# A change to a kernel

A Trainium2 kernel in raw Bass. Each change is traced through the code before it is run; then its result is given, and at the end why.

## The inputs

From the reference program:

~~~python
D_MODEL = 1024
BATCH = 1
SEQ = 512
DEPTH = 1
CHUNK = 64
Q_BLOCK = 128
PLE_DIM = 256
D_MIX = D_MODEL
D_ATTN = D_MIX // 2
D_CONV = D_MIX - D_ATTN
N_HEADS_A = 4
HEAD_DIM_V = D_ATTN // N_HEADS_A
HEAD_DIM_QK = HEAD_DIM_V // 2
CONV_WIDTH = 3
N_IN_PARTS = 8
D_IN = 4 * D_ATTN + 4 * D_CONV
EPS = 1e-6
SUBLN_EPS = 1e-5
DEPTH_2 = 2
N_MIXERS = 2
FOURIER_GROUPS = 4
FOURIER_GROUP_DIM = D_MODEL // FOURIER_GROUPS
RET_HEADS = 4
RET_QK_DIM = D_MODEL // RET_HEADS
RET_V_DIM = 2 * RET_QK_DIM
RET_CHUNK = 128
ROPE_BASE = 10000.0
D_FF = -(-8 * D_MODEL // (3 * 256)) * 256
_drawn_inputs = setup_inputs
def setup_inputs(seed=0):
    out = dict(first_inputs(seed))
    for name, value in second_inputs(seed + 1).items():
        if name != "x":
            out[name + "_2"] = value
    return out
def setup_inputs(seed=0):
    import zlib
    import numpy as np
    out = dict(_drawn_inputs(seed))
    spreads = {}
    factors = {'lambda_k1': 4.164,
     'lambda_q2': 4.39,
     'subln_gain': 6.354,
     'post_norm_gain': 4.275,
     'ple_norm_gain': 7.597,
     'b_ada_2': 5.312,
     'norm_mix_g_2': 44.333,
     'norm_ffn_g_2': 8.0,
     'final_norm_g_2': 8.049,
     'b_ada_final_2': 4.289}
    for name, (base, spread) in spreads.items():
        noise = np.random.default_rng([zlib.crc32(name.encode()), seed]).standard_normal(out[name].shape)
        drawn = base * np.exp(spread * noise) if base else spread * noise
        out[name] = __import__('jax').numpy.asarray(drawn.astype(out[name].dtype))
    for name, factor in factors.items():
        out[name] = (out[name] * factor).astype(out[name].dtype)
    return out
~~~

## The kernel

This version passes the check below. Parts that the changes do not touch are left out, as marked.

~~~python
import concourse.bass as bass
from concourse import mybir
from contextlib import ExitStack
P = 128
S = 512
D = 1024
KD = D // P
NH = 4
FF = 2816
FT = FF // P
NF = S // 2 + 2
HALF = (12, FT - 12)
TB = S // P
RING = 4
# ... lines 15 to 43 left out
CH = {}
_c = 0
for _name, _n in (("body", 8 * NH), ("out", 8), ("ple", 2), ("gate", 8), ("dft1", 1), ("dft2", 2), ("fout", 8),
# ... lines 47 to 49 left out
    CH[_name] = _c
# ... lines 51 to 55 left out
for _name, _n in (("body", 8 * NH), ("out", 8), ("ple", 8), ("gate", 8), ("dft1", 8), ("dft2", 8), ("fout", 8),
# ... lines 57 to 63 left out
for _t in range(_c):
    BANK.append(_t % RING)
for _t in range(TI["out"], TI["up0a"]):
    BANK[_t] = (0, 1, 2, 5, 6, 3, 4)[(_t - TI["out"]) % 7]
for _name, _order in (("fout", (4, 3, 0, 1, 2, 5, 6, 4)), ("down0a", (4, 5, 0, 1, 2, 3, 4, 5)), ("down0b", (4, 5, 0, 1, 2, 3, 4, 5)),
# ... lines 69 to 97 left out
def build(nc, W, ADA, XT, PT, COLS, DIST, ROPE, DECAY, OUT):
# ... lines 99 to 101 left out
    with ctx:
        def sb(name, shape, dt=fp32):
            return ctx.enter_context(nc.sbuf_tensor(name, shape, dt))
        def sem(name):
            return ctx.enter_context(nc.semaphore(name))
        w_raw = sb("w_raw", [P, RING, 1024])
        w_hi = sb("w_hi", [P, RING, 1024], f32r)
        w_lo = sb("w_lo", [P, RING, 1024], f32r)
# ... lines 110 to 179 left out
        edge_hi, edge_lo = (b[:, 10, 0:EVEN] for b in (b_hi, b_lo))
        def edge_rows(buf, m):
            return buf[:, 1 + 2 * (m // 4), m % 4 * P:(m % 4 + 1) * P]
        def fout_blocks(n, odd):
            slot = w_raw[:, (CH["fout"] + n) % RING, :]
            if n < 3:
                return slot[:, odd * S:(odd + 1) * S]
            return slot.rearrange("p (b two j) -> p b two j", two=2, j=P)[:, :, odd, :]
        GG, Y = area(0, 4), area(4, 4)
        COS, SIN = area(8), area(9)
        DEC = scr[:, 10 * S:10 * S + 896]
        RT = area(12, 4)
        VR = area(16, 2)
        raw_in = [sem(f"raw_in{s}") for s in range(RING)]
        whi = sem("whi")
        wlo = sem("wlo")
        w_used = sem("w_used")
        ada_in = [sem(f"ada_in{s}") for s in range(ADA_RING)]
        ada_sum, ada_folded = sem("ada_sum"), sem("ada_folded")
        ada_moved, ada_made = sem("ada_moved"), sem("ada_made")
        x_in = [sem(f"x_in{m}") for m in range(KD)]
        first_in, first_hi, rest_in, start_hi = sem("first_in"), sem("first_hi"), sem("rest_in"), sem("start_hi")
        cols_in, p_in, dist_in, rope_in, dec_in = (
            sem(n) for n in ("cols_in", "p_in", "dist_in", "rope_in", "dec_in"))
        const = sem("const")
        link_s = sem("dve_link")
        tile_ready, raw_ready, z_ready = sem("tile_ready"), sem("raw_ready"), sem("z_ready")
        pre_sum = sem("pre_sum")
        bank_read = [sem(f"bank_read{b}") for b in range(7)]
        aux_ready, aux_free = sem("aux_ready"), sem("aux_free")
        sq_ready, sq_added, r_ready = sem("sq_ready"), sem("sq_added"), sem("r_ready")
        res_done = sem("res_done")
        h_ready, h_hi, a_ready = sem("h_ready"), sem("h_hi"), sem("a_ready")
        lam_in, lam_e = sem("lam_in"), sem("lam_e")
        qk_scaled, qk_high = sem("qk_scaled"), sem("qk_high")
        za_t, sc_ready, sc_read, nm_ready, ex_ready, w_ready = (
            sem(n) for n in ("za_t", "sc_ready", "sc_read", "nm_ready", "ex_ready", "w_ready"))
        o_sum_hi, o_sum_lo = sem("o_sum_hi"), sem("o_sum_lo")
        v_hi, wt_hi, pv_ready, o_copied, o_sq, o_r, o_out, mix_hi, mix_ready = (
            sem(n) for n in ("v_hi", "wt_hi", "pv_ready", "o_copied", "o_sq", "o_r", "o_out", "mix_hi",
                             "mix_ready"))
        zc_t, cv_out = sem("zc_t"), sem("cv_out")
        y_sum, y_rest, sum_hi, sum_lo = (sem(n) for n in ("y_sum", "y_rest", "sum_hi", "sum_lo"))
        p_hi, p_ready = sem("p_hi"), sem("p_ready")
        x_new, xg_hi, xg_ready, e_ready = (sem(n) for n in ("x_new", "xg_hi", "xg_ready", "e_ready"))
        gt_s, xh, xl, shift_hi, shift_ready = (
# ... lines 226 to 233 stand in the diff
            sem(n) for n in ("half_h", "half_hi", "half_a", "half_scaled", "half_done", "fin"))
        hid_t, hid_hi, hid_ready = (sem(n) for n in ("hid_t", "hid_hi", "hid_ready"))
        signs, mid_ready, z_mirrored, z_sum, sine_done = (
            sem(n) for n in ("signs", "mid_ready", "z_mirrored", "z_sum", "sine_done"))
        x_scaled, x_done = sem("x_scaled"), sem("x_done")
        rot, rot_hi, rot_ready, v_mean, vv_hi, v_ready, gg_t, pd, pd_hi, y_sq, y_qs, y_r, y_f, y_hi, y_ready = (
            sem(n) for n in ("rot", "rot_hi", "rot_ready", "v_mean", "vv_hi", "v_ready", "gg_t", "pd", "pd_hi",
                             "y_sq", "y_qs", "y_r", "y_f", "y_hi", "y_ready"))
        out_done, e_ln, post_ln = sem("out_done"), sem("e_ln"), sem("post_ln")
        block = ctx.enter_context(nc.Block())
        def key_rows(buf):
            return buf[:, 9:12, :].rearrange("p k s -> p (k s)")
        def query_block(buf, b):
            rows = key_rows(buf).rearrange("p (s q) -> p s q", q=3 * P)
            return rows[:, 0:b + 1, b * P:(b + 1) * P] if b < 3 else rows[:, 1:4, 0:P]
        def key_row(s):
            return slice(7 * P, 8 * P) if s == 3 else slice(S * s, S * s + S - P * s)
        def score_at(b):
            return slice(P, 3 * P) if b == 1 else slice(0, (b + 1) * P)
        NORMS = dict(pre=0, post=1, ple=2, four=3, ffn0=4, rnorm=5, ffn1=6, final=7)
        def col(name, n=0, k=1):
            return cols[:, COL[name] + n:COL[name] + n + k]
        def added(v):
            return (0, 6, 13)[v]
        FRONT, BACK = slice(0, HT), slice(HT, S)
        front_tile = {4: TI["fout"] + 1, 6: TI["retout"], 7: TI["down1b"] + 2}
        def front_of(v, m):
            n = SPLIT[v].index(m)
            return banks[:, BANK[front_tile[v] + n] if v in front_tile else 6, FRONT]
        def back_of(t):
            return banks[:, BANK[t], BACK]
        def embedding_square(m):
            return banks[:, BANK[TI["ple"] + 6 + m % 2], :] if m else sqsum[:, :]
        def residual_made(eng, v, m):
            eng.wait_ge(res_done, (KD - 1) * (v - 4) + m)
        def wait_tile(eng, at, t):
            eng.wait_ge(tile_ready, at("tile", t + 1 - TI["out"]))
        def wait_raw(eng, at, t):
            eng.wait_ge(raw_ready, at("tile", t + 1))
        def read_out(ins, t):
            ins.then_inc(bank_read[BANK[t]], 1)
        def wait_read(eng, at, t):
            eng.wait_ge(bank_read[BANK[t]], at("bank", TURN[t] + 1))
        flat = At()
        @block.sync
        def _(sp):
            def load_w(at, c, first=False):
                if not first:
                    sp.wait_ge(wlo, at.pieces(c - RING + 1))
                r = c + min(max(c - CH["dft2"], 0), 2)
                src = W[r] if at.i is None else W[bass.ds(at("chunk", r), 1), :, :].rearrange("a p n -> (a p) n")
                sp.dma_start(w_raw[:, c % RING, :], src).then_inc(raw_in[c % RING], 16)
# ... lines 286 to 291 left out
            def load(at, k):
                load_w(at, pos[0], at.i is None and pos[0] < RING)
# ... lines 294 to 314 left out
            sp.dma_start(w_raw[:, 0, HT * 2:], W[0][:, HT * 2:]).then_inc(raw_in[0], 16)
# ... lines 316 to 327 left out
            assert pos == [CH["ple"] + 4, 5 * KD]
            until(CH["dft2"])
# ... lines 330 to 332 left out
            sp.wait_ge(edge_zero, 1)
            r0, step = CH["fout"] + 2, P // NH
            for g in range(NH - 1):
                sp.dma_start(EDGE_W[step * g:step * g + 1, 0:S], W[r0 + g][0:1, S:2 * S]).then_inc(edge_in, 16)
            pairs = W[r0 + NH - 1][0:1, :].rearrange("o (m two j) -> o m two j", two=2, j=P)
            sp.dma_start(EDGE_W[step * (NH - 1):step * (NH - 1) + 1, 0:S].rearrange("o (m j) -> o m j", j=P),
                         pairs[:, :, 1, :]).then_inc(edge_in, 16)
            for m in range(NH, KD):
                pairs = W[r0 + m][0:1, :].rearrange("o (g two j) -> o g two j", two=2, j=P)
                for g in range(NH):
                    sp.dma_start(EDGE_W[step * g:step * g + 1, m * P:(m + 1) * P],
                                 pairs[:, g, 1, :]).then_inc(edge_in, 16)
            until(CH["up0a"] + 10)
            turns(7 * KD // 4, 4, 1)
            until(CH["up1a"] + 10)
            turns(2 * KD // 4, 4, 1)
            until(N_LOAD)
            assert pos == [N_LOAD, N_ADA * KD], pos
            for done, count, part, first, last in ((half_done, 2, FRONT, 0, 2), (half_done, 4, FRONT, 2, 4),
                                                   (half_done, 6, FRONT, 4, 6), (fin, 2, FRONT, 6, 8),
                                                   (x_done, 2, BACK, 0, 2),
                                                   (x_done, 4, BACK, 2, 4), (fin, 4, BACK, 5, 7),
                                                   (fin, 5, BACK, 7, 8)):
                sp.wait_ge(done, count)
                sp.dma_start(OUT[:, first:last, part], X[:, first:last, part]).then_inc(out_done, 16)
            sp.wait_ge(out_done, 9 * 16)
        @block.gpsimd
        def _(pool):
            def lo_part(at, c, first=False):
                pool.wait_ge(whi, at("chunk", c + 1))
                for q in range(QUARTERS):
                    part = slice(q * QW, (q + 1) * QW)
                    pool.tensor_tensor(w_lo[:, c % RING, part], w_raw[:, c % RING, part],
                                       w_hi[:, c % RING, part].bitcast(fp32), ALU.subtract).then_inc(wlo, 1)
            for c in range(2):
                for q in range(QUARTERS):
                    if q % 2 == 0:
                        pool.wait_ge(*((whi, c + 1) if q else (first_hi if c else start_hi, 1)))
                    part = slice(q * QW, (q + 1) * QW)
                    pool.tensor_tensor(w_lo[:, c, part], w_raw[:, c, part], w_hi[:, c, part].bitcast(fp32),
                                       ALU.subtract).then_inc(wlo, 1)
            for c in range(2, 4):
                lo_part(flat, c)
            def lo_parts(first, last):
                n = (last - first) // 4
                with pool.Fori(0, n) as i:
                    at = At(i, chunk=4)
                    for s in range(4):
                        lo_part(at, first + s)
                for c in range(first + 4 * n, last):
                    lo_part(flat, c)
# ... lines 384 to 400 stand in the diff
            act.dma_start(cols[:, early_cols], COLS[:, early_cols]).then_inc(cols_in, 16)
            def split_w(at, c, first=False, free=False):
                if c >= N_LOAD:
                    return
                if at.i is None and 0 <= c - CH["fout"] < KD:
                    act.wait_ge(w_sum, c - CH["fout"] + 1)
                else:
                    act.wait_ge(raw_in[c % RING], at("slot", 16 * (c // RING + 1)))
                if not first and not free:
                    act.wait_ge(w_used, at("chunk", c - RING + 1))
                act.activation(w_hi[:, c % RING, :], w_raw[:, c % RING, :], ACT.Copy).then_inc(whi, 1)
            def square(at, v, m, src):
                if m >= 3:
                    act.wait_ge(sq_added, added(v) + m - 2)
                dst = sqsum[:, :] if m == 0 else sq[:, m % 2, :]
                act.activation(dst, src, ACT.Square).then_inc(sq_ready, 1)
            def rsqrt(u, n, eps, done, at=flat):
                act.preload_act_table_set("natural_log_exp_and_others")
                act.wait_ge(aux_ready, at("aux", u + 1))
                act.activation(rinv[:, :], aux, ACT.Ln, bias=eps, scale=1.0 / n).then_inc(aux_free, 1)
                act.wait_ge(aux_free, at("aux", u + 1))
                act.activation(rinv[:, :], rinv[:, :], ACT.Exp, scale=-0.5).then_inc(done, 1)
            def vector(g):
                return lambda m: mod[:, KD * g + m:KD * g + m + 1]
            def ada_move(g, at=flat):
                _, part, quads = turned_home(g)
                quads = quads.rearrange("p (f b) -> p f b", b=4)
                act.wait_ge(ada_folded, at("vector", g + 2))
                for b in range(4):
                    for q in range(4):
                        ins = act.activation(quads[32 * q:32 * q + 32, :, b], part[32 * b:32 * b + 32, q:32:4], ACT.Copy)
                ins.then_inc(ada_moved, 1)
            def split_squares(v):
                for n, m in enumerate(SPLIT[v]):
                    act.wait_ge(half_read, SPLIT_AT[v] + n + 1)
                    if v == 4:
                        wait_read(act, flat, front_tile[v] + n)
                    act.activation(front_of(v, m), X[:, m, FRONT], ACT.Square).then_inc(half_sq, 1)
            def back_square(v, t0, m):
                residual_made(act, v, m)
                dst = sq[:, 1, BACK] if (v, m) == (7, KD - 1) else back_of(t0 + m)
                act.activation(dst, X[:, m, BACK], ACT.Square).then_inc(sq_ready, 1)
            def front_rsqrt(v):
                act.wait_ge(half_stats, v - 3)
                act.activation(rinv[:, FRONT], aux[:, FRONT], ACT.Ln, bias=eps6, scale=1.0 / D).then_inc(half_ln, 1)
                act.wait_ge(half_ln, v - 3)
                act.activation(rinv[:, FRONT], rinv[:, FRONT], ACT.Exp, scale=-0.5).then_inc(half_r, 1)
# ... lines 448 to 488 left out
            def halves(c):
                if c:
                    act.activation(w_hi[:, c, 0:HT * 2], w_raw[:, c, 0:HT * 2], ACT.Copy).then_inc(first_hi, 1)
                act.wait_ge(raw_in[c], 16)
                act.activation(w_hi[:, c, HT * 2:], w_raw[:, c, HT * 2:], ACT.Copy).then_inc(whi, 1)
            for m in range(KD):
# ... lines 495 to 499 left out
                if m == 2:
                    act.wait_ge(raw_in[1], 16)
# ... lines 502 to 519 left out
            t0, c0 = TI["body"], CH["body"]
# ... lines 521 to 575 left out
            c0, t0 = CH["out"], TI["out"]
# ... lines 577 to 606 left out
            for m in range(KD):
# ... lines 608 to 610 left out
                if m == 1:
                    split_w(flat, CH["ple"] + 4)
                if 4 <= m < 7:
                    split_w(flat, CH["ple"] + m + 1)
# ... lines 615 to 618 left out
            c0, t0 = CH["gate"], TI["gate"]
# ... lines 620 to 644 left out
            for n in range(8):
                if n not in (0, 1, 3, 7):
                    split_w(flat, c0 + n + 4)
                if n == 0:
                    sum_high()
                    act.activation(alternating[:, 0:NF - 2:2], ones[0:1, 0:P], ACT.Copy)
                    act.activation(alternating[:, 1:NF - 2:2], ones[0:1, 0:P], ACT.Copy, scale=-1.0)
                    act.activation(alternating[:, NF - 2:NF], ones[0:1, 0:2], ACT.Copy).then_inc(signs, 1)
                if n == 1:
                    act.activation(shift_hl[:, :, 0], mod[:, 0:KD], ACT.Copy, scale=float(S)).then_inc(shift_hi, 1)
                    act.preload_act_table_set("natural_log_exp_and_others")
                    act.wait_ge(aux_ready, AUX["ple"] + 1)
                    act.activation(rinv[:, :], aux, ACT.Ln, bias=eps6, scale=1.0 / D).then_inc(e_ln, 1)
                    act.wait_ge(e_ln, 1)
                    act.activation(aux, rinv[:, :], ACT.Exp, scale=-0.5).then_inc(r_ready, 1)
                if n == 3:
                    for m in range(4):
                        gate_tile(m)
                        if m == 0:
                            split_w(flat, c0 + n + 4)
                    for m in range(3):
                        gate_post(m)
                if n > 3:
                    gate_tile(n)
                    gate_post(n - 1)
            gate_post(KD - 1)
            act.preload_act_table_set("natural_log_exp_and_others")
            act.wait_ge(aux_ready, AUX["four"] + 1)
            act.activation(rcol[:, :], aux[:, 0:TB], ACT.Ln, bias=eps6, scale=1.0 / D).then_inc(aux_free, 1)
            act.wait_ge(aux_free, AUX["four"] + 1)
            act.activation(rcol[:, :], rcol[:, :], ACT.Exp, scale=-0.5).then_inc(r_ready, 1)
            act.wait_ge(r_ready, NORMS["four"] + 1)
            c0, t1 = CH["dft1"], TI["dft1"]
            def mirrored(g):
                wait_tile(act, flat, t1 + 2 * g + 1)
                src, dst = banks[:, BANK[t1 + 2 * g + 1], :], FM[:, g % 2, :]
                act.activation(dst[:, 2 * P:S], src[:, 2 * P:S], ACT.Identity, bias=zero, scale=rcol[:, 3:4])
                if g == 0:
                    act.wait_ge(mid_ready, 1)
                act.activation(dst[:, 0:2 * P], src[:, 0:2 * P], ACT.Identity, bias=zero, scale=r_mid)
                act.activation(half_hi_row[0:1, 2 * P * g:2 * P * g + P + 1], src[0:1, 0:P + 1], ACT.Identity,
                               bias=zero[0:1], scale=rcol[0:1, 2:3]).then_inc(z_mirrored, 1)
            def sums_hi(g):
                act.wait_ge(z_sum, g + 1)
                act.activation(a_hi[:, 2 * g, :], banks[:, BANK[t1 + 2 * g], :], ACT.Copy).then_inc(z_hi, 1)
            mirrored(0)
            for g in range(1, NH):
                mirrored(g)
                sums_hi(g - 1)
            split_w(flat, c0 + 3)
            sums_hi(NH - 1)
            c0, t0 = CH["dft2"], TI["dft2"]
            def sine_high(g):
                act.wait_ge(sine_done, g + 1)
                act.activation(b_hi[:, 2 * g + 1, 0:2 * P], banks[:, BANK[t0 + 2 * g], 0:2 * P], ACT.Identity,
                               scale=but0, bias=zero).then_inc(sine_hi, 1)
            def cosine_high(g):
                act.wait_ge(cos_fixed, g + 1)
                act.activation(b_hi[:, 2 * g, 0:EVEN], banks[:, BANK[t0 + 2 * g + 1], 0:EVEN],
                               ACT.Copy).then_inc(cos_hi, 1)
            sine_high(0)
            act.wait_ge(aux_free, AUX["fshift"] + 1)
            for g in range(NH):
                step = P // NH
                ins = act.activation(shift_edge[step * g:step * g + 1, :], corr[0:1, NH + g:NH + g + 1], ACT.Copy)
            ins.then_inc(edge_shift, 1)
            cosine_high(0)
            sine_high(1)
            split_w(flat, c0 + 3, free=True)
            cosine_high(1)
            sine_high(2)
            cosine_high(2)
            sine_high(3)
            act.wait_ge(edge_fixed, 1)
            step = P // NH * (NH - 1) + 1
            act.activation(edge_hi[0:step, :], aux[0:step, 0:EVEN], ACT.Copy).then_inc(edge_hi_made, 1)
            split_w(flat, c0 + 4)
            cosine_high(3)
            act.wait_ge(edge_in, 16 * (NH + NH * NH))
            act.activation(a_hi[:, 1, :], EDGE_W[:, 0:S], ACT.Copy)
            act.activation(a_hi[:, 3, :], EDGE_W[:, S:2 * S], ACT.Copy).then_inc(edge_w_hi, 1)
            split_w(flat, c0 + 5)
            c0, t0 = CH["fout"], TI["fout"]
            act.preload_act_table_set("natural_log_exp_and_others")
            split_w(flat, c0 + 4)
            split_w(flat, c0 + 5)
            ada_move(4)
            residual_squares(4, t0, (0, 1))
            split_w(flat, c0 + 6)
            residual_squares(4, t0, (2,))
            split_w(flat, c0 + 7)
            residual_squares(4, t0, (3, 4))
            split_w(flat, c0 + 8)
            residual_squares(4, t0, (5,))
            split_w(flat, c0 + 9)
            def up_body(at, c, t, j, g=None):
                for n in range(2):
                    if n == 1 and g is not None:
                        ada_move(g, at)
                    split_w(at, c + 2 * n + 4)
# ... lines 745 to 753 left out
            def swiglu(layer, v, t0):
                split_norm(4 + 2 * layer, 1 + 2 * layer, AUX[f"ffn{layer}"], t0, vector(6 * layer + 3),
                           CH[f"up{layer}a"])
                for part, n_hid in zip("ab", HALF):
                    c, t = CH[f"up{layer}{part}"], TI[f"up{layer}{part}"]
# ... lines 759 to 782 left out
                    c, t = CH[f"down{layer}{part}"], TI[f"down{layer}{part}"]
# ... lines 784 to 796 left out
            swiglu(0, 5, TI["fout"])
            act.dma_start(scr[:, 8 * S:10 * S], ROPE).then_inc(rope_in, 16)
            split_norm(5, 2, AUX["rnorm"], TI["down0b"], vector(6), CH["ret"])
# ... lines 800 to 857 left out
            keys_queries(flat, CH["ret"], TI["ret"])
            head(flat, CH["ret"] + 4, TI["ret"] + 4)
            c0, t0 = CH["retbody"], TI["retbody"]
# ... lines 861 to 867 left out
            c0, t0 = CH["retout"], TI["retout"]
# ... lines 869 to 892 left out
        def _(dve):
# ... lines 894 to 917 left out
                    dst, b = mod[:, KD * g:KD * g + KD], col("b_ada", KD * g, KD)
                else:
                    dst = mod_rows[:, bass.ds(at("eight", KD * (g + 1)), KD)]
                    b = cols[:, bass.ds(at("eight", COL["b_ada"] + KD * g), KD)]
                link(dve.tensor_reduce(ada_col, quads.rearrange("p (f b) -> p f b", b=4), AX.X, ALU.add), at)
                dve.tensor_tensor(dst, ada_col, b, ALU.add).then_inc(ada_made, 1)
            def ada_fold(g, at=flat):
                turned, part, _ = turned_home(g)
                dve.wait_ge(ada_sum, at("ada", KD * (g + 1)))
                link(dve.transpose(turned, ada_acc[:, :]), at)
                dve.tensor_reduce(part, turned.rearrange("p (j q) -> p j q", q=32), AX.X, ALU.add).then_inc(ada_folded, 1)
            def add_square(v, m):
                if m < 1:
                    return
                dve.wait_ge(sq_ready, 8 * v + m + 1)
                if m >= 2:
                    dve.wait_ge(sq_added, added(v) + m - 1)
                dve.tensor_tensor(sqsum[:, :], sqsum[:, :], sq[:, m % 2, :], ALU.add).then_inc(sq_added, 1)
            def add_sums(m, tokens, sums, gate):
                x = X[:, m, tokens]
                return dve.scalar_tensor_tensor(out=x, in0=banks[:, BANK[TI["fout"] + m], sums], scalar=gate[:, m:m + 1],
                                                in1=x, op0=ALU.mult, op1=ALU.add)
            g_plus, g_minus = mod[:, 2 * KD:3 * KD], gs[:, 0:KD]
            half = S // 2
            def fourier_front(m):
                wait_tile(dve, flat, TI["fout"] + m)
                link(add_sums(m, FRONT, slice(0, half), g_plus))
                return add_sums(m, slice(1, half), slice(half + 1, S), g_plus)
            def fourier_back(m):
                link(add_sums(m, BACK, slice(half, 0, -1), g_plus))
                return add_sums(m, slice(half + 1, S), slice(S - 1, half, -1), g_minus)
            def fourier_tile(m):
                t = TI["fout"] + m
                wait_tile(dve, flat, t)
                for ins in (add_sums(m, FRONT, slice(0, half), g_plus), add_sums(m, BACK, slice(half, 0, -1), g_plus)):
                    ins.then_inc(link_s, 1)
                dve.wait_ge(link_s, linked[0] + 1)
                add_sums(m, slice(1, half), slice(half + 1, S), g_plus)
                linked[0] += 2
                dve.wait_ge(link_s, linked[0])
                ins = add_sums(m, slice(half + 1, S), slice(S - 1, half, -1), g_minus)
                if m:
                    ins.then_inc(res_done, 1)
                else:
                    read_out(ins, t)
            def row_sums(n):
# ... lines 964 to 970 stand in the diff
            def front_tile_made(v, m, g):
                if v == 4:
                    fourier_front(m).then_inc(half_read, 1)
                    return
                dve.wait_ge(half_ready, SPLIT_AT[v] + SPLIT[v].index(m) + 1)
                dve.scalar_tensor_tensor(out=X[:, m, FRONT], in0=front_of(v, m),
                                         scalar=mod[:, KD * g + m:KD * g + m + 1], in1=X[:, m, FRONT],
                                         op0=ALU.mult, op1=ALU.add).then_inc(half_read, 1)
            def back_tile_made(v, t0, m, g):
                if v == 4:
                    fourier_back(m).then_inc(res_done, 1)
                    return
                wait_tile(dve, flat, t0 + m)
                dve.scalar_tensor_tensor(out=X[:, m, BACK], in0=back_of(t0 + m),
                                         scalar=mod[:, KD * g + m:KD * g + m + 1], in1=X[:, m, BACK],
                                         op0=ALU.mult, op1=ALU.add).then_inc(res_done, 1)
            def add_full(v, t0, m):
                dve.wait_ge(sq_ready, 8 * v + m + 1)
                wait_read(dve, flat, t0 + m - 1)
                read_out(dve.tensor_tensor(sqsum[:, :], sqsum[:, :], banks[:, BANK[t0 + m], :], ALU.add), t0 + m)
            def add_front(v, t0, m):
                n = SPLIT_AT[v] + SPLIT[v].index(m) + 1
                dve.wait_ge(half_sq, n)
                if m == SPLIT[v][0]:
                    wait_read(dve, flat, t0 + m - 1)
                else:
                    dve.wait_ge(half_sum, n - 1)
                dve.tensor_tensor(sqsum[:, FRONT], sqsum[:, FRONT], front_of(v, m), ALU.add).then_inc(half_sum, 1)
            def add_back(v, t0, m):
                dve.wait_ge(sq_ready, 8 * v + m + 1)
                wait_read(dve, flat, t0 + m - 1)
                read_out(dve.tensor_tensor(sqsum[:, BACK], sqsum[:, BACK], back_of(t0 + m), ALU.add), t0 + m)
            def front_end(v, t0, g):
                if v != 6:
                    add_full(v, t0, SPLIT[v][0] - 1)
                for m in SPLIT[v]:
                    front_tile_made(v, m, g)
                    if (v, m) == (6, SPLIT[6][0]):
                        add_full(v, t0, m - 1)
                    add_front(v, t0, m)
            def split_norm(name, v, a, shift, t0, g, gain_of):
                low, full = [half_h, half_hi, half_a], [h_ready, h_hi, a_ready]
                def mult(m, part):
                    base = KH * (a - 1) if part is FRONT else 8 * a
                    up, _, done = low if part is FRONT else full
                    if m >= 2:
# ... lines 1017 to 1019 left out
                def lo(m, part):
# ... lines 1021 to 1023 left out
                    dve.scalar_tensor_tensor(out=a_lo[:, m, part], in0=normed_of(m, part), scalar=shift(m),
                                             in1=a_hi[:, m, part].bitcast(fp32), op0=ALU.add,
                                             op1=ALU.subtract).then_inc(done, 1)
# ... lines 1027 to 1095 left out
            def raw_low(m):
                dve.wait_ge(h_hi, m + 1)
                dve.scalar_tensor_tensor(out=a_lo[:, m, :], in0=X[:, m, :], scalar=col("pre", m),
                                         in1=a_hi[:, m, :].bitcast(fp32), op0=ALU.mult,
                                         op1=ALU.subtract).then_inc(a_ready, 1)
# ... lines 1101 to 1119 left out
            link(dve.tensor_tensor(neglam, lamv[:, 1:2], lamv[:, 0:1], ALU.subtract))
# ... lines 1121 to 1152 left out
            def weights_lo(at, b):
# ... lines 1154 to 1156 left out
                ins = dve.tensor_tensor(query_block(b_lo, b), src, query_block(b_hi, b).bitcast(fp32), ALU.subtract)
                if b == 3:
                    last = key_row(3)
                    ins = dve.tensor_tensor(key_rows(b_lo)[:, last], aux[:, 3 * P:S],
                                            key_rows(b_hi)[:, last].bitcast(fp32), ALU.subtract)
# ... lines 1162 to 1172 left out
            with dve.Fori(0, NH) as i:
# ... lines 1174 to 1179 left out
                for n in range(2):
                    dve.wait_ge(qk_high, at("two", n + 1))
                    read_out(dve.tensor_tensor(qk_lo[n], banks[:, BANK[t0 + n], :], qk_hi[n].bitcast(fp32),
                                               ALU.subtract), t0 + n)
# ... lines 1184 to 1194 left out
                dve.tensor_tensor(b_lo[:, 8, :], aux, b_hi[:, 8, :].bitcast(fp32), ALU.subtract).then_inc(aux_free, 1)
# ... lines 1196 to 1232 left out
                dve.scalar_tensor_tensor(out=b_lo[:, bass.ds(i + 4, 1), :].rearrange("p a s -> p (a s)"),
                                         in0=tmp[:, 0, :], scalar=0.5,
                                         in1=b_hi[:, bass.ds(i + 4, 1), :].rearrange("p a s -> p (a s)").bitcast(fp32),
                                         op0=ALU.mult, op1=ALU.subtract).then_inc(mix_ready, 1)
                dve.wait_ge(o_sum_hi, at("one", 1))
                dve.tensor_tensor(b_lo[:, 8, :], sqsum[:, :], b_hi[:, 8, :].bitcast(fp32),
                                  ALU.subtract).then_inc(o_sum_lo, 1)
# ... lines 1240 to 1248 left out
                dve.tensor_tensor(b_lo[:, bass.ds(i, 1), :].rearrange("p a s -> p (a s)"), tmp[:, 0, :],
                                  b_hi[:, bass.ds(i, 1), :].rearrange("p a s -> p (a s)").bitcast(fp32),
                                  ALU.subtract).then_inc(mix_ready, 1)
# ... lines 1252 to 1257 left out
            for n in range(8):
# ... lines 1259 to 1266 left out
                if n == 2:
                    dve.wait_ge(p_hi, 1)
                    dve.tensor_tensor(b_lo[:, 8:10, :].rearrange("p k s -> p (k s)"), PV,
                                      b_hi[:, 8:10, :].rearrange("p k s -> p (k s)").bitcast(fp32),
                                      ALU.subtract).then_inc(p_ready, 1)
            t1 = TI["ple"]
            def xg_lo(m):
                dve.wait_ge(xg_hi, m + 1)
                dve.tensor_tensor(a_lo[:, m, :], X[:, m, :], a_hi[:, m, :].bitcast(fp32),
                                  ALU.subtract).then_inc(xg_ready, 1)
# ... lines 1277 to 1296 left out
            dve.tensor_tensor(b_lo[:, 10, :], sqsum[:, :], b_hi[:, 10, :].bitcast(fp32),
                              ALU.subtract).then_inc(sum_lo, 1)
# ... lines 1299 to 1309 left out
            dve.scalar_tensor_tensor(out=shift_hl[:, :, 1], in0=mod[:, 0:KD], scalar=float(S),
                                     in1=shift_hl[:, :, 0].bitcast(fp32), op0=ALU.mult,
                                     op1=ALU.subtract).then_inc(shift_ready, 1)
            def xg_low(m):
# ... lines 1314 to 1317 left out
                for n, src in enumerate((X[:, m, 0:MID], X[:, m, S - 1:MID - 1:-1])):
                    part = slice(MID, S) if n else slice(0, MID)
                    ins = dve.scalar_tensor_tensor(out=XL[:, m, part], in0=src, scalar=gs[:, KD + m:KD + m + 1],
                                                   in1=XH[:, m, part].bitcast(fp32), op0=ALU.mult, op1=ALU.subtract)
# ... lines 1322 to 1349 left out
            td = TI["dft1"]
            def token_pairs(g):
                dve.wait_ge(z_mirrored, g + 1)
                low, high = banks[:, BANK[td + 2 * g], :], banks[:, BANK[td + 2 * g + 1], :]
                for h in range(2):
                    for first, last, op in ((0, P + 1, ALU.add), (P + 1, 2 * P, ALU.subtract)):
                        part = slice(2 * P * h + first, 2 * P * h + last)
                        ins = dve.scalar_tensor_tensor(out=low[:, part], in0=low[:, part], scalar=rcol[:, h:h + 1],
                                                       in1=FM[:, g % 2, part], op0=ALU.mult, op1=op)
                ins.then_inc(z_sum, 1)
                row = slice(2 * P * g, 2 * P * g + P + 1)
                read_out(dve.scalar_tensor_tensor(out=half_lo_row[0:1, row], in0=high[0:1, 0:P + 1],
                                                  scalar=rcol[0:1, 2:3], in1=half_hi_row[0:1, row].bitcast(fp32),
                                                  op0=ALU.mult, op1=ALU.subtract), td + 2 * g + 1)
            def sums_lo(g):
                dve.wait_ge(z_hi, g + 1)
                read_out(dve.tensor_tensor(a_lo[:, 2 * g, :], banks[:, BANK[td + 2 * g], :],
                                           a_hi[:, 2 * g, :].bitcast(fp32), ALU.subtract), td + 2 * g)
            token_pairs(0)
            for g in range(1, NH):
                token_pairs(g)
                sums_lo(g - 1)
            dve.wait_ge(aux_ready, AUX["fshift"] + 1)
            first, edge = (aux[:, 2 * NH * n:2 * NH * (n + 1)].rearrange("p (g n) -> p g n", n=2) for n in range(2))
            link(dve.tensor_reduce(corr[:, 0:NH], first, AX.X, ALU.add))
            link(dve.tensor_copy(corr[:, NH:2 * NH], corr[:, 0:NH]))
            dve.tensor_reduce(corr[0:1, NH:2 * NH], edge[0:1], AX.X, ALU.add).then_inc(aux_free, 1)
            sums_lo(NH - 1)
            dve.wait_ge(aux_free, AUX["fshift"] + 1)
            t0 = TI["dft2"]
            def sine_low(g):
                t = t0 + 2 * g
                dve.wait_ge(sine_hi, g + 1)
                read_out(dve.scalar_tensor_tensor(out=b_lo[:, 2 * g + 1, 0:2 * P], in0=banks[:, BANK[t], 0:2 * P],
                                                  scalar=but0, in1=b_hi[:, 2 * g + 1, 0:2 * P].bitcast(fp32),
                                                  op0=ALU.mult, op1=ALU.subtract), t)
            def cosine_fix(g):
                t = t0 + 2 * g + 1
                wait_tile(dve, flat, t)
                sums = banks[:, BANK[t], :]
                dve.memset(sums[:, EVEN - 1:EVEN], 0.0)
                dve.tensor_tensor(sums[:, 0:1], sums[:, 0:1], corr[:, g:g + 1], ALU.add).then_inc(cos_fixed, 1)
            def cosine_low(g):
                t = t0 + 2 * g + 1
                dve.wait_ge(cos_hi, g + 1)
                read_out(dve.tensor_tensor(b_lo[:, 2 * g, 0:EVEN], banks[:, BANK[t], 0:EVEN],
# ... lines 1396 to 1402 stand in the diff
            cosine_low(0)
            cosine_fix(1)
            sine_low(2)
            cosine_low(1)
# ... lines 1407 to 1413 stand in the diff
            dve.tensor_tensor(aux[rows, 0:1], aux[rows, 0:1], shift_edge[rows, :], ALU.add).then_inc(edge_fixed, 1)
            cosine_fix(3)
            dve.wait_ge(edge_hi_made, 1)
# ... lines 1417 to 1422 stand in the diff
                                        a_hi[:, 1 + 2 * n, :].bitcast(fp32), ALU.subtract)
            ins.then_inc(edge_w, 1)
            t0 = TI["fout"]
            row_sums(4)
            row_sums(5)
            ada_fold(4)
            fourier_tile(0)
            fourier_tile(1)
            row_sums(6)
            ada_collect(4)
            dve.wait_ge(ada_made, 6)
            scale_columns(2, col("ffn", 0, KD), 4)
            fourier_tile(2)
            add_full(4, t0, 1)
            row_sums(7)
            fourier_tile(3)
            add_full(4, t0, 2)
            fourier_tile(4)
            add_full(4, t0, 3)
            fourier_tile(5)
            add_full(4, t0, 4)
            front_end(4, t0, 2)
            def up_body(at, t, j, steps_of_ada=0):
                for n in range(2):
                    dve.wait_ge(hid_t, at("hid", j + n + 1))
                    g, u = t + 2 * n, t + 2 * n + 1
                    read_out(dve.scalar_tensor_tensor(out=SG[:, n, :], in0=T2[:, n, :], scalar=1.0,
                                                      in1=banks[:, BANK[g], :], op0=ALU.add, op1=ALU.mult), g)
                    wait_tile(dve, at, t + 2 * n + 1)
                    wait_read(dve, at, t + 2 * n)
                    read_out(dve.tensor_tensor(HD[:, n, :], SG[:, n, :], banks[:, BANK[u], :], ALU.mult), u)
                    dve.wait_ge(hid_hi, at("hid", j + n + 1))
                    k = j % FT % HALF[0] + n
                    if at.i is None:
                        hi, lo = b_hi[:, k, :], b_lo[:, k, :]
                    else:
                        hi, lo = (b[:, bass.ds(at("hid", k), 1), :].rearrange("p a s -> p (a s)") for b in (b_hi, b_lo))
                    dve.scalar_tensor_tensor(out=lo, in0=HD[:, n, :], scalar=0.5, in1=hi.bitcast(fp32),
                                             op0=ALU.mult, op1=ALU.subtract).then_inc(hid_ready, 1)
                    ada(at, steps_of_ada)
            def swiglu(layer, v, a_in, with_ada, t_in, g_in):
                g0 = 6 * layer
                split_norm(f"ffn{layer}", v - 1, a_in, vector(g0 + 3), t_in, g_in, gain(2 + 2 * layer))
                for part, n_hid in zip("ab", HALF):
                    t = TI[f"up{layer}{part}"]
                    j = layer * FT + (0 if part == "a" else HALF[0])
                    first = 1 if part == "a" else 0
# ... lines 1470 to 1529 left out
            def rotate(at, t):
                def rot_lo(n):
                    dve.wait_ge(rot_hi, at("four", n + 1))
                    dve.tensor_tensor(b_lo[:, n, :], RT[:, 1 + 2 * (n % 2), :], b_hi[:, n, :].bitcast(fp32),
                                      ALU.subtract).then_inc(rot_ready, 1)
                for n in range(2):
# ... lines 1536 to 1544 left out
                    dve.tensor_tensor(RT[:, 1, :], RT[:, 0, :], RT[:, 1, :], ALU.subtract).then_inc(rot, 1)
# ... lines 1546 to 1558 left out
            def head(at, t):
                for n in range(5):
# ... lines 1561 to 1564 left out
                    if n:
                        dve.wait_ge(vv_hi, at("four", n))
                        dve.scalar_tensor_tensor(out=b_lo[:, 3 + n, :], in0=VR[:, (n - 1) % 2, :],
                                                 scalar=vmean[:, n - 1:n], in1=b_hi[:, 3 + n, :].bitcast(fp32),
                                                 op0=ALU.add, op1=ALU.subtract).then_inc(v_ready, 1)
# ... lines 1570 to 1572 left out
                def score_lo(n):
                    dve.wait_ge(pd_hi, at("four", n + 1))
                    read_out(dve.tensor_tensor(b_lo[:, 8 + n, :], tmp[:, n % 2, :], b_hi[:, 8 + n, :].bitcast(fp32),
                                               ALU.subtract), t + 1 + n)
# ... lines 1577 to 1600 left out
                dve.tensor_tensor(b_lo[:, 4, :], sqsum[:, :], b_hi[:, 4, :].bitcast(fp32), ALU.subtract).then_inc(y_rest, 1)
# ... lines 1602 to 1607 left out
                def y_low(n):
                    dve.wait_ge(y_hi, at("four", n + 1))
                    dve.scalar_tensor_tensor(out=b_lo[:, 8 + n, :], in0=Y[:, n, :], scalar=0.5,
                                             in1=b_hi[:, 8 + n, :].bitcast(fp32), op0=ALU.mult,
                                             op1=ALU.subtract).then_inc(y_ready, 1)
# ... lines 1613 to 1676 left out
        def _(pe):
            pos = [0, 0]
            def chunk_begins(at, width, fine=False, waits=True):
                c, q = pos
                slot = c % RING
# ... lines 1682 to 1923 left out
            pos[0] = CH["body"] + 4
            body_rest(last)
            pos[0] = CH["out"]
# ... lines 1927 to 1950 left out
            t0, c0 = TI["dft1"], CH["dft1"]
            slot = c0 % RING
# ... lines 1953 to 1998 left out
            c0 = CH["dft2"]
            begun = set()
            def table(h, cos):
# ... lines 2002 to 2006 left out
                return w_hi[:, c % RING, w], w_lo[:, c % RING, w]
# ... lines 2008 to 2050 left out
            def fourier_out(t0, ts):
                seen, opened = set(), set()
                for k, m in gemm_order(KD, KD):
# ... lines 2054 to 2072 left out
                    if k == KD - 1:
                        if m == 0:
                            pe.wait_ge(aux_free, AUX["edge"] + 1)
                            pe.wait_ge(edge_w, 1)
# ... lines 2077 to 2092 left out
            pos[0] = CH["fout"]
            fourier_out(TI["fout"], TI["dft2"])
            def swiglu(layer, a_in, with_ada, v, t_in):
                for part, n_hid in zip("ab", HALF):
                    c, t = CH[f"up{layer}{part}"], TI[f"up{layer}{part}"]
# ... lines 2098 to 2119 left out
                    pos[0] = CH[f"down{layer}{part}"]
# ... lines 2121 to 2123 left out
            swiglu(0, 1, True, 5, TI["fout"])
# ... lines 2125 to 2185 left out
            pos[0] = CH["retout"]
# ... lines 2187 to 2278 left out
        np.broadcast_to(lam, (P, 256)), np.broadcast_to(slopes, (P, NH)), np.eye(P, dtype=np.float32),
# ... lines 2280 to 2290 left out
~~~

## The check

Each version is built for the chip and then run in the instruction-level simulator with its race detector on. The run must end, and the outputs must be finite and agree with the reference within bounds. A version can fail by a data race, a semaphore race, a deadlock, NaN or inf, wrong values, a read of memory that it has not written, or a refusal by the build. The simulator fills memory that was never written with NaN and refuses most reads of bytes that still belong to an earlier tile.

## Change 1, to the kernel above

~~~diff
--- before.py
+++ after.py
@@ -226,8 +226,8 @@
             sem(n) for n in ("gt_s", "xh", "xl", "shift_hi", "shift_ready"))
         z_hi, sine_hi, cos_fixed, cos_hi, edge_fixed, edge_hi_made, edge_shift = (
             sem(n) for n in ("z_hi", "sine_hi", "cos_fixed", "cos_hi", "edge_fixed", "edge_hi_made", "edge_shift"))
-        edge_zero, edge_in, edge_w_hi, edge_w, w_sum, even_sum = (
-            sem(n) for n in ("edge_zero", "edge_in", "edge_w_hi", "edge_w", "w_sum", "even_sum"))
+        edge_zero, edge_in, edge_w_hi, edge_w, w_sum = (
+            sem(n) for n in ("edge_zero", "edge_in", "edge_w_hi", "edge_w", "w_sum"))
         half_ready, half_read, half_sq, half_sum, half_stats, half_ln, half_r = (
             sem(n) for n in ("half_ready", "half_read", "half_sq", "half_sum", "half_stats", "half_ln", "half_r"))
         half_h, half_hi, half_a, half_scaled, half_done, fin = (
@@ -384,17 +384,6 @@
             lo_parts(4, CH["fout"])
             pool.wait_ge(xl, KD)
             pool.memset(EDGE_W, 0.0).then_inc(edge_zero, 1)
-            for n in range(2):
-                c = CH["fout"] + n
-                even, odd = fout_blocks(n, 0), fout_blocks(n, 1)
-                pool.wait_ge(raw_in[c % RING], 16 * (c // RING + 1))
-                pool.memset(odd[0:1, :], 0.0).then_inc(even_sum, 1)
-                pool.wait_ge(even_sum, 3 * n + 1)
-                pool.tensor_tensor(even, even, odd, ALU.add).then_inc(even_sum, 1)
-                pool.wait_ge(even_sum, 3 * n + 2)
-                pool.tensor_tensor(odd, odd, odd, ALU.add).then_inc(even_sum, 1)
-                pool.wait_ge(even_sum, 3 * n + 3)
-                pool.tensor_tensor(odd, odd, even, ALU.subtract).then_inc(w_sum, 1)
             lo_parts(CH["fout"], N_LOAD)
         @block.scalar
         def _(act):
@@ -964,7 +953,6 @@
                 c = CH["fout"] + n
                 even, odd = fout_blocks(n, 0), fout_blocks(n, 1)
                 dve.wait_ge(raw_in[c % RING], 16 * (c // RING + 1))
-                dve.wait_ge(w_sum, n)
                 link(dve.scalar_tensor_tensor(out=even, in0=odd, scalar=but0, in1=even, op0=ALU.mult, op1=ALU.add))
                 dve.scalar_tensor_tensor(out=odd, in0=odd, scalar=twice_but0, in1=even, op0=ALU.mult,
                                          op1=ALU.subtract).then_inc(w_sum, 1)
@@ -1396,7 +1384,8 @@
                                            b_hi[:, 2 * g, 0:EVEN].bitcast(fp32), ALU.subtract), t)
             link(dve.tensor_scalar(g_minus, g_plus, -1.0, None, ALU.mult))
             rows = slice(0, P // NH * (NH - 1) + 1)
-            row_sums(2)
+            for n in range(2):
+                row_sums(n)
             sine_low(0)
             cosine_fix(0)
             sine_low(1)
@@ -1407,7 +1396,7 @@
             cosine_fix(2)
             sine_low(3)
             cosine_low(2)
-            row_sums(3)
+            row_sums(2)
             dve.wait_ge(aux_ready, AUX["edge"] + 1)
             dve.wait_ge(edge_shift, 1)
             dve.memset(aux[rows, EVEN - 1:EVEN], 0.0)
@@ -1417,6 +1406,7 @@
             dve.tensor_tensor(edge_lo[rows, :], aux[rows, 0:EVEN], edge_hi[rows, :].bitcast(fp32),
                               ALU.subtract).then_inc(aux_free, 1)
             cosine_low(3)
+            row_sums(3)
             dve.wait_ge(edge_w_hi, 1)
             for n in range(2):
                 ins = dve.tensor_tensor(a_lo[:, 1 + 2 * n, :], EDGE_W[:, n * S:(n + 1) * S],
~~~

### Trace

1. The diff, in order.
 - Semaphore list: `even_sum` goes; `w_sum` and the edge semaphores stay.
 - Pool queue: the loop for n = 0, 1 goes. It touched the `fout` chunks 0 and 1 in `w_raw`, waited on `raw_in`, and incremented `even_sum` and `w_sum`.
 - `row_sums` on Vector: `dve.wait_ge(w_sum, n)` goes.
 - Vector, before `sine_low(0)`: `row_sums(2)` becomes `row_sums(0)`, `row_sums(1)`.
 - Vector, after `cosine_low(2)`: `row_sums(3)` becomes `row_sums(2)`.
 - Vector, after `cosine_low(3)`: `row_sums(3)` is added.

2. The name `even_sum`. Its only printed uses are the removed waits and increments on Pool. No printed line still asks for it.

3. Arithmetic of the replaced chunks. Pool set row 0 of `odd` to zero, made even' = even + odd, then odd' = 2·odd − even'. `row_sums` makes even' = odd·but0 + even and odd' = odd·twice_but0 − even'. Does `but0` give the same result? It is used in `sine_high` as a per-partition scale, and chunks 2 to 7 already went through the same two instructions with the same `fout_blocks` addressing. For n < 3 the blocks are the halves 0:512 and 512:1024 of the slot, both [128, 512], so shapes match. If `but0` is 0 in partition 0 and 1 elsewhere, as its name and the memset of `odd[0:1]` suggest, the values are equal; its definition is in lines left out. All operands are SBUF fp32, legal on Vector. The first instruction goes through `link`, so the read of `even` by the second is ordered by a wait on completion, which the Trainium skill page "VectorE: DVE Perf Modes" asks for on a same-engine read after write.

4. Order of `w_sum` increments. Before, Pool raised it to 1 and 2, and Vector's `dve.wait_ge(w_sum, 2)` in `row_sums(2)` kept the order. Now all increments, for n = 0 to 7, come from one in-order Vector queue. `split_w` waits `w_sum >= c - CH["fout"] + 1`, so value n + 1 means chunk n is made. No mixed producers remain, and the removed wait closes without a semaphore race.

5. Edge rows. The edge DMAs take their rows from `W` in DRAM for r0 = CH["fout"] + 2 onwards and write `EDGE_W`. They do not read the `w_raw` slots, so the moved sums do not change their source. The memset of `EDGE_W` stays on Pool behind `xl`, and `edge_zero` is still raised. Pool goes straight to `lo_parts(CH["fout"], N_LOAD)`, whose first wait is `whi >= CH["fout"] + 1`.

6. Who needs `w_sum >= 1` first? The chunk table gives `("dft1", 1), ("dft2", 2), ("fout", 8)`, so CH["dft2"] = CH["dft1"] + 1 and CH["fout"] = CH["dft1"] + 3. On ACT, `c0 = CH["dft1"]`, and after the `mirrored` loop stands `split_w(flat, c0 + 3)`, which is `fout` chunk 0. Cross-check from the gate loop: it splits c0 + n + 4 for n = 4, 5, 6, which are gate + 8 = dft1, dft2 + 0 and dft2 + 1. n = 7 would be `fout` + 0 and is skipped. Later, in dft2, `split_w(flat, c0 + 3, free=True)` is `fout` + 1, followed by c0 + 4 and c0 + 5, which are `fout` + 2 and + 3. The count is consistent.

7. Which branch does that split take? `flat = At()` has `at.i is None`, as `load` and `split_w` use it, and c − CH["fout"] = 0 lies in 0..7. The line is therefore `act.wait_ge(w_sum, 1)`. It is placed on ACT as
 `mirrored(3)`, `sums_hi(2)`, `split_w(flat, c0 + 3)`, `sums_hi(NH - 1)`.
 So ACT raises `z_hi` to 3, then stops until `w_sum` is 1. Only afterwards does `sums_hi(3)` raise `z_hi` to 4.

8. Where does Vector now raise `w_sum` to 1? Its stream by hand:
 - `token_pairs(0)`.
 - g = 1: `token_pairs(1)`, `sums_lo(0)` waits `z_hi >= 1`.
 - g = 2: `token_pairs(2)`, `sums_lo(1)` waits `z_hi >= 2`.
 - g = 3: `token_pairs(3)`, `sums_lo(2)` waits `z_hi >= 3`, which ACT has supplied.
 - The `corr` reductions, raising `aux_free`.
 - `sums_lo(NH - 1)`: `dve.wait_ge(z_hi, g + 1)` with g = 3, so `z_hi >= 4`.
 - Then the definitions for dft2, the `g_minus` instruction, and `row_sums(0)`.
 `row_sums(0)` stands behind the wait for `z_hi >= 4`.

9. Can anything else break the circle? `z_hi` is raised only in `sums_hi` in the printed lines, four times in all. `w_sum` was raised by Pool for n = 0 and 1 and by `row_sums`. The Pool increments are removed, and every printed call of `row_sums` is later than `sums_lo(3)`. ACT waits for Vector's `row_sums(0)`; Vector waits for ACT's `sums_hi(3)`. Both queues are in order, and a semaphore wait blocks everything behind it. The Trainium skill page "Debugging Trainium Hangs" names an unsatisfiable set of semaphore waits as a cause of a hang. Before the change, Pool's n = 0 pass waited only for `raw_in` and its own `even_sum`, after `xl` and the memset, so it supplied `w_sum` = 1 independently of `z_hi`.

10. The remaining placements, briefly. `split_w` of `fout` + 1 follows `sine_high(1)`, and `row_sums(1)` is before `sine_low(0)`, so that one would be satisfied. `fout` + 2 comes before `cosine_high(3)` and after the edge copy; `row_sums(2)` stands before the `edge_fixed` work, and would also be satisfied. `fout` + 3 comes after `cosine_high(3)` and `edge_w_hi`; `row_sums(3)` stands after `cosine_low(3)`, which needs only `cosine_high(3)`, and before Vector's wait on `edge_w_hi`. Only the first chunk is in a cycle.

11. Weighing. Values, operand legality and semaphore ordering closed, with the constant `but0` defined in unseen lines. The cycle of step 9 does not depend on timing: ACT sits at `w_sum >= 1` and Vector at `z_hi >= 4` on every schedule, before any output of the Fourier layer. The forecast is a deadlock.

Verdict before the run: it deadlocks (chance of passing: 3 in 100).

### Result

The version deadlocked.

~~~text
DeadlockException: Deadlock detected!
simulate(): machine quiescent with 27 timeline(s) still parked — deadlock:
  core 0 I-10572: parked on SemWait { wait: SyncWait { sync_type: semaphore, id: 105, ant_name: Some("wlo"), wait_mode: sem_ge_reg, wait_value: None, wait_reg: Some("SP_tmp_242") }, receive_overhead_ns: 0 }
  core 0 I-1135: parked on SemWait { wait: SyncWait { sync_type: semaphore, id: 201, ant_name: Some("w_sum"), wait_mode: sem_ge_imm, wait_value: Some(1), wait_reg: None }, receive_overhead_ns: 4 }
  core 0 I-3160: parked on SemWait { wait: SyncWait { sync_type: semaphore, id: 190, ant_name: Some("z_hi"), wait_mode: sem_ge_imm, wait_value: Some(4), wait_reg: None }, receive_overhead_ns: 7 }
  core 0 I-6000: parked on SemWait { wait: SyncWait { sync_type: semaphore, id: 138, ant_name: Some("bank_read2"), wait_mode: sem_ge_imm, wait_value: Some(13), wait_reg: None }, receive_overhead_ns: 29 }
[cut]
~~~

## Trying a fix

Step 9 found it: I-1135 at `w_sum` >= 1 is ACT's split of `fout` chunk 0, I-3160 at `z_hi` >= 4 is Vector's `sums_lo(3)`. The other printed waits likely follow; the list is cut. Exchanging ACT's two lines breaks the circle and keeps the sums on Vector.

~~~diff
--- before.py
+++ after.py
@@ -681,6 +681,6 @@
                 mirrored(g)
                 sums_hi(g - 1)
+            sums_hi(NH - 1)
             split_w(flat, c0 + 3)
-            sums_hi(NH - 1)
             c0, t0 = CH["dft2"], TI["dft2"]
             def sine_high(g):
~~~

`sums_hi(3)` needs only `z_sum` >= 4, which Vector raises before its wait for `z_hi` >= 4. Vector then reaches `row_sums(0)` and releases the split. Semaphore counts and the order of splits stay. `row_sums(2)` used to stand there, so chunks 0 and 1 have likely arrived by then. The remaining risk is a hidden dependency in the unseen queues, or `but0` differing from its assumed values; both look small. Chance of passing: 91 in 100.

The patched version passed the check.

The pass confirms that exchanging ACT's two lines breaks the circle, and that no second fault stops the check; the patched version was not run on a chip. It cures the fault: no wait is weakened or added, and the sums of `fout` chunks 0 and 1 stay on Vector. ACT gives up starting that split before `sums_hi(3)`. That chunks 0 and 1 have arrived by then rested partly on left-out lines.

## Why change 1 failed

An in-order queue must not wait for an increment that another queue makes only after a later instruction of the first. ACT's split of `fout` chunk 0 broke this once its `w_sum` came from Vector. Before the change, the Pool loop supplied it without the fourth `z_hi`, which protected the same ACT order.

A chip would hang as well (not run): these waits cannot be satisfied on any schedule.

The trace in hindsight. The forecast of a deadlock was right; steps 7 to 9 decided it, and step 6's chunk arithmetic recounts correctly: 1 + 2 chunks put CH["fout"] at CH["dft1"] + 3, and gate + 11 is the `fout` chunk that n = 7 skips. Step 3 rested on left-out lines for the value of `but0`; the patched version, which keeps the new Vector sums for chunks 0 and 1, supports that those values agree within the check. It also supports step 10, that the later splits of `fout` + 1 to + 3 form no cycle.

To carry over. When an increment that a wait counts moves to another in-order queue, list the waits ahead of it there, and check that none needs, directly or through other queues, an increment which the consumer's queue issues only after that wait.
